# A change to a kernel

A Trainium2 kernel in raw Bass. Each change is traced through the code before it is run; then its result is given, and at the end why.

## The inputs

From the reference program:

~~~python
D_MODEL = 1024
BATCH = 1
SEQ = 512
DEPTH = 1
GDN_H = 4
GDN_DK = 128
GDN_DV = 128
GDN_W = GDN_H * GDN_DV
CONV_W = 4
CHUNK = 64
SB_H = 4
SB_D = 128
SB_W = SB_H * SB_D
Q_BLOCK = 128
MEM_H = 4
MEM_D = 128
MEM_W = MEM_H * MEM_D
N_MEM = 256
N_BRANCH = 3
D_FF = 4 * D_MODEL
EPS = 1e-6
IN_SIZES = (3 * GDN_W, GDN_W, GDN_H, GDN_H, 3 * SB_W, MEM_W, N_BRANCH * D_MODEL)
D_IN = sum(IN_SIZES)
kernel_name = "hybrid_gdn_stickbreak_memxattn_gated_merge"
_drawn_inputs = setup_inputs
def setup_inputs(seed: int = 0) -> dict:
    key = jax.random.key(seed)
    ks = jax.random.split(key, 24)
    f32 = jnp.float32
    nrm = lambda k, shape, scale: jax.random.normal(k, shape, f32) * scale
    gain = lambda k, n: 1.0 + 0.02 * jax.random.normal(k, (DEPTH, n), f32)
    dt = jnp.exp(jax.random.uniform(ks[5], (DEPTH, GDN_H), f32, np.log(1e-3), np.log(1e-1)))
    return {
        "x": nrm(ks[0], (BATCH, SEQ, D_MODEL), 1.0),
        "mem": nrm(ks[1], (BATCH, N_MEM, D_MODEL), 1.0),
        "norm1_g": gain(ks[2], D_MODEL),
        "w_in": nrm(ks[3], (DEPTH, D_MODEL, D_IN), D_MODEL ** -0.5),
        "conv_w": nrm(ks[4], (DEPTH, CONV_W, 3 * GDN_W), CONV_W ** -0.5),
        "a_log": jnp.log(jax.random.uniform(ks[6], (DEPTH, GDN_H), f32, 1.0, 16.0)),
        "dt_bias": jnp.log(jnp.expm1(dt)),
        "gdn_norm_g": gain(ks[7], GDN_DV),
        "sb_q_norm_g": gain(ks[8], SB_D),
        "sb_k_norm_g": gain(ks[9], SB_D),
        "mem_norm_g": gain(ks[10], D_MODEL),
        "w_mem_kv": nrm(ks[11], (DEPTH, D_MODEL, 2 * MEM_W), D_MODEL ** -0.5),
        "mem_q_norm_g": gain(ks[12], MEM_D),
        "mem_k_norm_g": gain(ks[13], MEM_D),
        "w_br_gdn": nrm(ks[14], (DEPTH, GDN_W, D_MODEL), GDN_W ** -0.5),
        "w_br_sb": nrm(ks[15], (DEPTH, SB_W, D_MODEL), SB_W ** -0.5),
        "w_br_mem": nrm(ks[16], (DEPTH, MEM_W, D_MODEL), MEM_W ** -0.5),
        "w_o": nrm(ks[17], (DEPTH, D_MODEL, D_MODEL), D_MODEL ** -0.5),
        "norm2_g": gain(ks[18], D_MODEL),
        "w_up": nrm(ks[19], (DEPTH, D_MODEL, D_FF), D_MODEL ** -0.5),
        "w_down": nrm(ks[20], (DEPTH, D_FF, D_MODEL), D_FF ** -0.5),
    }
def setup_inputs(seed=0):
    import zlib
    import numpy as np
    out = dict(_drawn_inputs(seed))
    spreads = {}
    factors = {'norm1_g': 4.036,
     'gdn_norm_g': 21.83,
     'sb_q_norm_g': 32.046,
     'sb_k_norm_g': 27.096,
     'mem_norm_g': 8.0,
     'mem_q_norm_g': 8.0,
     'mem_k_norm_g': 8.0,
     'norm2_g': 12.304}
    for name, (base, spread) in spreads.items():
        noise = np.random.default_rng([zlib.crc32(name.encode()), seed]).standard_normal(out[name].shape)
        drawn = base * np.exp(spread * noise) if base else spread * noise
        out[name] = __import__('jax').numpy.asarray(drawn.astype(out[name].dtype))
    for name, factor in factors.items():
        out[name] = (out[name] * factor).astype(out[name].dtype)
    return out
~~~

## The kernel

This version passes the check below. Parts that the changes do not touch are left out, as marked.

~~~python
import numpy as np
import concourse.bass as bass
from concourse import mybir
from contextlib import ExitStack
def hybrid_layer_kernel(nc, x, mem, norm1_g, w_in, conv_w, a_log, dt_bias, gdn_norm_g, sb_q_norm_g,
                        sb_k_norm_g, mem_norm_g, w_mem_kv, mem_q_norm_g, mem_k_norm_g, w_br_gdn,
                        w_br_sb, w_br_mem, w_o, norm2_g, w_up, w_down, out):
    F32, F32R, I32 = mybir.dt.float32, mybir.dt.float32r, mybir.dt.int32
    ALU, ACT, AX = mybir.AluOpType, mybir.ActivationFunctionType, mybir.AxisListType
    P = 128
    SEQ, D = x.shape[1], x.shape[2]
    N_MEM = mem.shape[1]
    H, DH, CHUNK = 4, 128, 64
    HW = H * DH
    EPS = 1e-6
    TT, KT = SEQ // P, D // P
    MT = N_MEM // P
    FF = w_up.shape[2]
    KU = 2
    KH = 4
    SLOTS = 4
    UW = 512
    QUARTERS = FF // D
    SCALE = float(DH) ** -0.5
    MASKED = -1e30
    CONV = conv_w.shape[1]
    C_GDN, C_Z = 0, 3 * HW
    C_AB = C_Z + HW
# ... lines 29 to 31 left out
    win = w_in[0].rearrange("(t p) n -> p t n", p=P)
    wkv = w_mem_kv[0].rearrange("(t p) n -> p t n", p=P)
    wbr = [w[0].rearrange("(t p) n -> p t n", p=P) for w in (w_br_sb, w_br_mem, w_br_gdn)]
    wo = w_o[0].rearrange("(t p) n -> p t n", p=P)
# ... lines 36 to 45 stand in the diff
    stage("sbv", 0, win, C_SB + 2 * HW, "AA", KT, TT, kt0=(0, KH))
    stage("memq", 0, win, C_MEMQ, "AA", KT, TT, kt0=(0, KH))
    stage("memk", 0, wkv, 0, "BB", KT, MT, kt0=(0, KH))
# ... lines 49 to 55 stand in the diff
    for br in range(3):
        for half in range(2):
            stage("gate", 2 * br + half, win, C_GATE + GATE_OF[br] * D + half * UW, "AA", KT, TT, kt0=(0, KH))
            stage("branch", 2 * br + half, wbr[br], half * UW, "B", H, TT, kt0=(BR_KT0[br],))
    for half in range(2):
# ... lines 61 to 70 stand in the diff
    LOOP_GROUPS = 4
    LOOP_UNITS = LOOP_GROUPS * GU
    LOOP_PIECES = LOOP_UNITS * TT
    TIMELINE = []
    placed = [0]
    def pieces_of(stage_name, i):
        return [n for n, p in enumerate(PIECES)
# ... lines 78 to 84 stand in the diff
    def dense_to(stage_name, i=0):
# ... lines 86 to 110 stand in the diff
        dense(5)
        step("sb_suffix", h)
        dense(4)
        step("sb_out", h)
        dense(2)
    dense_to("conv", 2)
    for part in (1, 0, 2):
# ... lines 118 to 127 stand in the diff
    for h in range(H):
        if h + 1 < H:
            step("mem_scores", h + 1)
        dense(2)
        step("mem_T", h)
        dense(2)
# ... lines 134 to 154 stand in the diff
            elif name == "gdn_oT":
                if t == 2:
                    assert placed[0] > max(pieces_of("branch", 1))
# ... lines 158 to 162 left out
    limit[0] = len(PIECES)
# ... lines 164 to 182 left out
    with ctx:
        def sb(name, shape, dt=F32):
            return ctx.enter_context(nc.sbuf_tensor(name, shape, dt))
        w_raw = sb("w_raw", [P, SLOTS, KU * UW])
        w_hi = sb("w_hi", [P, SLOTS, KU * UW], F32R)
# ... lines 188 to 192 left out
        slab_S = sb("slab_S", [P, 12, UW])
        slab_C = sb("slab_C", [P, 12, UW])
        slab_M = sb("slab_M", [P, 8, UW])
        slab_Z = sb("slab_Z", [P, TT, UW])
        work = sb("work", [P, 8, UW])
# ... lines 198 to 203 left out
        ident, neg_ones, tri_inc, tri_after, neg_tri, neg_big = (mats[:, i, :] for i in range(6))
        lvl = [mats[:, 6 + i, :] for i in range(6)]
        small = sb("small", [P, 440])
        used = [0]
# ... lines 208 to 220 stand in the diff
        beta = cols(TT * H).rearrange("p (t c) -> p t c", c=H)
        gcum = cols(TT * H).rearrange("p (t c) -> p t c", c=H)
        eg = cols(TT * H).rearrange("p (t c) -> p t c", c=H)
        e2 = cols(TT * H).rearrange("p (t c) -> p t c", c=H)
# ... lines 225 to 229 left out
        banks = [ctx.enter_context(nc.psum_tensor(f"sum{i}", [P, UW], F32)) for i in range(TT)]
        pa = [ctx.enter_context(nc.psum_tensor(f"mixer{i}", [P, UW], F32)) for i in range(4)]
        def heads_of(ap):
            return ap.rearrange("p (h d) -> p h d", h=H)
        def per_head(c):
            return c.unsqueeze(2).to_broadcast([P, H, DH])
# ... lines 236 to 244 stand in the diff
            sb_scored sb_abs sb_exp sb_ln sb_soft sb_summed sb_att sb_oT sb_hi sb_ready
            tanh_done silu_done qk_squared qk_summed qk_read factors_ready
# ... lines 247 to 253 left out
        S = {n: ctx.enter_context(nc.semaphore(n)) for n in names}
        raw_landed = [ctx.enter_context(nc.semaphore(f"raw_landed{i}")) for i in range(SLOTS)]
        bank_free = [ctx.enter_context(nc.semaphore(f"bank_free{i}")) for i in range(TT)]
        block = ctx.enter_context(nc.Block())
        def wait_emptied(eng, name, i, j):
            bank, use = EMPTIED[name, i, j]
            eng.wait_ge(bank_free[bank], use)
        def wait_mixed(eng, i, j):
            if i < 2:
                wait_emptied(eng, "branch", i, j)
            else:
# ... lines 265 to 270 stand in the diff
        def held(places, half, part, cols=slice(None)):
            buf, kt = places[half]
            return buf[:, part, kt:kt + KH, cols]
        HEADS = ([(sbq_T, t, g_sbq) for t in range(TT)] + [(sbk_T, t, g_sbk) for t in range(TT)] +
# ... lines 275 to 282 left out
        (g_kbg, g_decayed, g_lower, g_at, g_eg, g_state, g_Tt, g_T, g_X, g_C0, g_C1, g_wT, g_vnew, g_o,
         g_sq) = [heads_of(slab_M[:, i, :]) for i in range(8)] + [heads_of(work[:, i, :]) for i in range(7)]
        g_C = [g_C0, g_C1]
        def conv_tile(part, t):
# ... lines 287 to 293 stand in the diff
                sp.wait_ge(S["w_ready"], freed)
            sp.dma_start(w_raw[:, u % SLOTS, 0:kts * width].rearrange("p (t n) -> p t n", t=kts), src)\
              .then_inc(raw_landed[u % SLOTS], 16)
        @block.sync
        def _(sp):
# ... lines 299 to 311 stand in the diff
                    for t in range(TT):
                        sp.dma_start(norm_source(t), x[0, t * P:(t + 1) * P, :].rearrange("p (a n) -> p a n", a=2))\
                          .then_inc(S["x_again"], 16)
                load(sp, u, UNITS[u]["src"], u - SLOTS + 1)
            with sp.Fori(0, QUARTERS) as q:
                for n in range(LOOP_UNITS):
                    group, k = n // GU, KU * (n % GU)
                    if group < 2:
                        src = wup[:, k:k + KU, bass.ds(q * D + group * UW, UW)]
                    else:
                        src = wdown[:, bass.ds(q * KT + k, KU), (group - 2) * UW:(group - 1) * UW]
                    load(sp, NU + n, src, NU + n - SLOTS + 1 + q * LOOP_UNITS)
            for half in range(2):
                for t in range(TT):
                    sp.wait_ge(bank_free[t], BANK_USES[t] + (QUARTERS - 1) * LOOP_GROUPS + 3 + half)
                    sp.dma_start(out[0, t * P:(t + 1) * P, half * UW:(half + 1) * UW], slab_C[:, 2 * t + half, :])\
                      .then_inc(S["stored"], 16)
            sp.wait_ge(S["stored"], 16 * 2 * TT)
        @block.gpsimd
        def _(pool):
            sel = [0]
            def then(ins):
                sel[0] += 1
                ins.then_inc(S["masks_step"], 1)
                pool.wait_ge(S["masks_step"], sel[0])
            def blocks(dst, size, value):
                v = dst.rearrange("p (b s) -> p b s", s=size)
                then(pool.memset(dst, value))
                then(pool.affine_select(out=v, in_=v, compare_op=ALU.is_ge, fill=0.0, base=0,
                                        pattern=[[-size, P // size], [0, size]], channel_multiplier=1))
                then(pool.affine_select(out=v, in_=v, compare_op=ALU.is_ge, fill=0.0, base=size - 1,
                                        pattern=[[size, P // size], [0, size]], channel_multiplier=-1))
# ... lines 344 to 374 stand in the diff
        @block.tensor
        def _(pe):
# ... lines 377 to 381 left out
            def weights(slot, n, a, b):
                v = [w[:, slot, 0:n] for w in (w_hi, w_lo)]
                return [w[:, a:b] for w in v]
# ... lines 385 to 391 stand in the diff
                    pe.wait_ge(bank_free[p["bank"]], p["use"] - 1)
                if unit["stage"] == "sbq" and unit["first"]:
                    pe.wait_ge(S["act_ready"], 2 * (j + 1))
                if unit["stage"] == "memk" and p["opens_unit"]:
                    pe.wait_ge(S["act_ready"], 2 * (TT + MT))
                if unit["stage"] == "branch" and p["opens_unit"]:
                    pe.wait_ge(S[("sb_ready", "ms_ready", "g_ready")[unit["i"] // 2]], H)
# ... lines 399 to 407 stand in the diff
                        last = product(banks[p["bank"]][:, :], a, w, opens, closes)
                    else:
# ... lines 410 to 412 left out
            def four(dst, lhs, rhs, transpose=False):
                for h in range(H):
                    if transpose:
                        last = pe.transpose(dst[:, h, :], lhs[:, h, :], ident)
                    else:
                        last = pe.matmul(dst[:, h, :], lhs[:, h, :], rhs[:, h, :], start=True, stop=True)
                return last
            pe.wait_ge(S["ident_ready"], 1)
            for what, *i in TIMELINE:
                if what == "dense":
# ... lines 423 to 432 stand in the diff
                        for k in range(KH):
                            last = pe.transpose(pah[2 * (n % 2) + half][:, k, :], xn[:, half, k * P:(k + 1) * P], ident)
                        last.then_inc(S["norm_T_done"], 1)
                elif what == "heads_T":
                    m = i[0]
                    pe.wait_ge(S["head_scaled"], m + 1)
                    if m < 4:
# ... lines 440 to 446 stand in the diff
                    pe.wait_ge(S["masks_ready"], 1)
                    pe.wait_ge(S["head_ready"], 3 * TT + MT)
# ... lines 449 to 466 left out
                elif what == "sb_out":
                    h = i[0]
                    pe.wait_ge(S["sb_att"], 3 * (h + 1))
                    for j in range(TT):
                        wait_emptied(pe, "sbv", 0, j)
# ... lines 472 to 510 left out
                elif what == "mem_T":
# ... lines 512 to 518 left out
                    for m in range(MT):
                        for t in range(TT):
                            first = (t % 2) * N_MEM + m * P
# ... lines 522 to 531 left out
                elif what == "gdn_gram":
# ... lines 533 to 544 left out
                    four(pah[0], kT, kT).then_inc(S["g_grams"], 1)
# ... lines 546 to 550 left out
                elif what == "inv_T":
                    t = i[0]
                    pe.wait_ge(S["i_Tt"], 6 * t + 1)
                    four(pah[2], g_Tt, None, transpose=True).then_inc(S["i_T"], 1)
                elif what == "inv_X":
# ... lines 556 to 558 left out
                    four(pah[0], g_C[n % 2], g_T).then_inc(S["i_X"], 1)
                elif what == "inv_P":
                    t, n = i
                    pe.wait_ge(S["i_X_copied"], 5 * t + n + 1)
                    pe.wait_ge(S["i_Tt"], 6 * t + n + 1)
                    if n + 1 < len(LEVELS):
# ... lines 565 to 575 stand in the diff
                    pe.wait_ge(S["g_k_scaled"], t + 1)
                    four(pah[3], conv_tile(2, t), None, transpose=True).then_inc(S["g_vT_done"], 1)
                elif what == "gdn_uw":
                    t = i[0]
                    pe.wait_ge(S["i_Tt"], 6 * (t + 1))
                    pe.wait_ge(S["g_v_scaled"], t + 1)
                    four(pah[2], g_kbg, g_Tt).then_inc(S["g_uw"], 1)
# ... lines 583 to 604 left out
                elif what == "gdn_update":
# ... lines 606 to 613 left out
                        last = pe.matmul(pah[1][r, h, :], g_at[r, h, r], g_vnew[r, h, :], start=False, stop=True,
                                         skip_group_check=True)
# ... lines 616 to 622 stand in the diff
                    n = half * TT + t
                    wait_mixed(pe, 4 + half, t)
                    if n >= 4:
                        pe.wait_ge(S["mixT_ready"], n - 3)
                    else:
                        pe.wait_ge(S["g_ready"], TT)
# ... lines 629 to 642 left out
            with pe.Fori(0, QUARTERS) as q:
                for n in range(LOOP_UNITS):
# ... lines 645 to 648 left out
                    if group == 2:
                        pe.wait_ge(S["up_ready"], KU * (kp + 1) + q * KT)
                    for j in range(TT):
                        if kp == 0:
                            pe.wait_ge(bank_free[j], BANK_USES[j] + group + q * LOOP_GROUPS)
# ... lines 654 to 666 left out
        def _(act):
            at, order = [0], [0]
            def link(ins):
# ... lines 670 to 685 stand in the diff
                act.wait_ge(S["piece_done"], p["done"])
# ... lines 687 to 703 stand in the diff
                elif name == "ab":
                    act.activation(work[:, 6, :], src, ACT.Copy).then_inc(bank_free[bank], 1)
                elif name == "z":
                    act.activation(slab_Z[:, j, :], src, ACT.Tanh, scale=0.5).then_inc(S["z_tanh"], 1)
                elif name == "gate":
# ... lines 709 to 712 left out
                    act.activation(gate_t[:, j, :], src, ACT.Tanh, scale=0.5).then_inc(bank_free[bank], 1)
            def high_part(u, n, landed, freed):
                slot = u % SLOTS
                act.wait_ge(raw_landed[slot], landed)
                if freed is not None:
                    act.wait_ge(S["piece_done"], freed)
# ... lines 719 to 752 stand in the diff
                    dst, t, gain = HEADS[m]
                    if m == 0:
                        act.wait_ge(S["gain_scaled"], 1)
                    act.wait_ge(S["head_T_done"], m + 1)
                    act.activation(dst[:, :, t * P:(t + 1) * P], pah[m % 4], ACT.Copy, scale=gain)\
                       .then_inc(S["head_ready"], 1)
                elif what == "sb_scores":
# ... lines 760 to 765 left out
                    act.activation(sb_exps, sb_exps, ACT.Exp, scale=-1.0).then_inc(S["sb_exp"], 1)
# ... lines 767 to 788 left out
                elif what == "silu":
# ... lines 790 to 793 left out
                    act.activation(slab_S[:, n * H:(n + 1) * H, :], slab_C[:, part * H:(part + 1) * H, :], ACT.Tanh,
                                   scale=0.5).then_inc(S["tanh_done"], 1)
# ... lines 796 to 897 left out
            def quarter(q, units):
                ahead = SLOTS - 1
# ... lines 900 to 914 left out
        def _(dve):
            at, order = [0], [0]
            def link(ins):
                order[0] += 1
                ins.then_inc(S["dve_order"], 1)
                dve.wait_ge(S["dve_order"], order[0])
            def rsqrt(dst, src, mult, add, v=None, a=None, src_read=None):
                n = src.shape[1]
                if v is None:
                    v, a = nt_v[:, 0:n], nt_a[:, 0:n]
                link(dve.tensor_scalar(v, src, mult, add, ALU.mult, ALU.add))
                if src_read is not None:
                    dve.sem_inc(src_read, 1)
                link(dve.tensor_scalar(a.bitcast(I32), v.bitcast(I32), 1, None, ALU.logical_shift_right))
                link(dve.tensor_scalar(dst.bitcast(I32), a.bitcast(I32), -1.0, float(0x5F3759DF), ALU.mult, ALU.add))
                for _ in range(3):
                    link(dve.tensor_tensor(a, dst, dst, ALU.mult))
                    link(dve.scalar_tensor_tensor(out=a, in0=a, scalar=-0.5, in1=v, op0=ALU.mult, op1=ALU.mult))
                    link(dve.scalar_tensor_tensor(out=dst, in0=a, scalar=1.5, in1=dst, op0=ALU.add, op1=ALU.mult))
            def evacuate(p):
                unit, j, bank = UNITS[p["unit"]], p["j"], p["bank"]
                name, src = unit["stage"], banks[p["bank"]]
# ... lines 937 to 954 stand in the diff
                        ins = dve.scalar_tensor_tensor(out=y[:, tap:], in0=src[:, 0:SEQ - tap], scalar=w,
                                                       in1=y[:, tap:], op0=ALU.mult, op1=ALU.add)
                        if tap < CONV - 1:
                            link(ins)
                    ins.then_inc(bank_free[bank], 1)
                elif name == "z":
                    z = slab_Z[:, j, :]
                    dve.wait_ge(S["z_tanh"], j + 1)
                    dve.scalar_tensor_tensor(out=z, in0=z, scalar=1.0, in1=src[:, :], op0=ALU.add, op1=ALU.mult)\
                       .then_inc(bank_free[bank], 1)
                elif name == "branch":
                    mix = slab_S[:, 2 * j + unit["i"] % 2, :]
                    dve.wait_ge(S["piece_done"], p["done"])
                    wait_emptied(dve, "gate", unit["i"], j)
                    dst = mix if unit["i"] < 2 else gate_t[:, j, :]
                    ins = dve.scalar_tensor_tensor(out=dst, in0=gate_t[:, j, :], scalar=1.0, in1=src[:, :],
                                                   op0=ALU.add, op1=ALU.mult)
                    ins.then_inc(bank_free[bank], 1)
                    if unit["i"] >= 2:
                        dve.wait_ge(bank_free[bank], p["use"])
                        dve.tensor_tensor(mix, mix, gate_t[:, j, :], ALU.add).then_inc(S["mixed"], 1)
                elif name == "wo":
                    dve.wait_ge(S["piece_done"], p["done"])
                    dve.wait_ge(S["x_again"], 16 * TT)
# ... lines 979 to 987 stand in the diff
                        p = PIECES[at[0]]
                        at[0] += 1
# ... lines 990 to 1013 stand in the diff
                    h = i[0]
                    widths = ((0, SEQ), (1, SEQ - P), (2, SEQ - P))
# ... lines 1016 to 1022 left out
                elif what == "sb_out":
                    h = i[0]
                    dve.wait_ge(S["sb_hi"], h + 1)
                    dve.tensor_tensor(act_B[:, 1, h, :], pa[3][:, :], act_B[:, 0, h, :].bitcast(F32), ALU.subtract)\
# ... lines 1027 to 1032 stand in the diff
                    dve.wait_ge(S["ab_ln"], 1)
                    link(dve.scalar_tensor_tensor(out=glog, in0=tg, scalar=0.0, in1=gcum, op0=ALU.max, op1=ALU.add))
                    dve.scalar_tensor_tensor(out=glog, in0=glog, scalar=-1.0,
# ... lines 1036 to 1039 left out
                elif what == "decay_sums":
                    dve.wait_ge(S["decay_sums"], 1)
# ... lines 1042 to 1065 left out
                elif what == "mem_scores":
# ... lines 1067 to 1070 left out
                    top, total = mx[h % 2], rs[h % 2]
                    for n in range(TT // 2):
                        dve.reduce_max(total[:, 2 * n:2 * n + 2], pa[n][:, :].rearrange("p (t m) -> p t m", m=N_MEM),
                                       axis=AX.X).then_inc(S["ms_top"], 1)
# ... lines 1075 to 1086 left out
                elif what == "gdn_gram":
# ... lines 1088 to 1092 left out
                    for h in range(H):
                        ins = dve.tensor_scalar(g_decayed[:, h, :], pah[3][:, h, :], gcum[:, t, h:h + 1], 0.0,
# ... lines 1095 to 1097 left out
                    for h in range(H):
                        ins = dve.scalar_tensor_tensor(out=g_decayed[:, h, :], in0=g_decayed[:, h, :],
# ... lines 1100 to 1136 left out
                    dve.tensor_tensor(g_Tt, g_Tt, pah[1], ALU.subtract).then_inc(S["i_Tt"], 1)
# ... lines 1138 to 1154 left out
                    dve.tensor_tensor(z, g_o, z, ALU.mult).then_inc(S["g_o_scaled"], 1)
# ... lines 1156 to 1210 left out
def kernel(**inputs):
# ... lines 1212 to 1215 left out
    for name in _INS:
        a = np.ascontiguousarray(inputs[name])
        arrays[f"in_{name}"] = a
        args.append(nc.dram_tensor(f"in_{name}", a.shape, mybir.dt.from_np(a.dtype), kind="ExternalInput").ap())
    shape = arrays["in_x"].shape
    args.append(nc.dram_tensor("layer_out", shape, mybir.dt.float32, kind="ExternalOutput").ap())
    hybrid_layer_kernel(nc, *args)
    return run_bass_kernel_spmd(nc, [arrays], core_ids=[0]).results[0]["layer_out"]
~~~

## The check

Each version is built for the chip and then run in the instruction-level simulator with its race detector on. The run must end, and the outputs must be finite and agree with the reference within bounds. A version can fail by a data race, a semaphore race, a deadlock, NaN or inf, wrong values, a read of memory that it has not written, or a refusal by the build. The simulator fills memory that was never written with NaN and refuses most reads of bytes that still belong to an earlier tile. The race detector takes semaphore waits and drains, with what follows from them, as order. Queue order serves between TensorE's matmuls and transposes, except in the row-tile case below; on another engine it does not order a compute instruction's write after an earlier compute instruction's read, whatever the distance. It also counts as data races, when nothing orders them, two engines on one PSUM bank and 32-partition quadrant, reads included; two matmuls from different row tiles of one tiling mode into one bank and quadrant; and two Pool instructions in which different Q7 cores both read or both write the same 16 partitions, the cores being counted from each operand's start partition. A wait on an engine's compute instruction covers its earlier compute instructions. Most reads of SBUF or PSUM bytes last written under another tensor's name are refused, padding included.

## Change 1, to the kernel above

~~~diff
--- before.py
+++ after.py
@@ -36,10 +36,10 @@
     wup = w_up[0].rearrange("(t p) n -> p t n", p=P)
     wdown = w_down[0].rearrange("(t p) n -> p t n", p=P)
     UNITS = []
-    def stage(name, i, w, col, act, kts, tiles, kind="tok", bank0=0, kt0=(0, 0), width=UW):
-        for n, k in enumerate(range(0, kts, KU)):
-            UNITS.append(dict(stage=name, i=i, src=w[:, k:k + KU, col:col + width], act=act[k // KH], kt0=kt0[k // KH] + k % KH,
-                              first=n == 0, last=k + KU == kts, kind=kind,
+    def stage(name, i, w, col, act, kts, tiles, kind="tok", bank0=0, kt0=(0, 0), width=UW, ku=KU):
+        for n, k in enumerate(range(0, kts, ku)):
+            UNITS.append(dict(stage=name, i=i, src=w[:, k:k + ku, col:col + width], act=act[k // KH], kt0=kt0[k // KH] + k % KH,
+                              first=n == 0, last=k + ku == kts, kind=kind,
                               outs=[(bank0 + j, j) for j in range(tiles)]))
     stage("sbq", 0, win, C_SB, "AA", KT, TT, kt0=(0, KH))
     stage("sbk", 0, win, C_SB + HW, "AA", KT, TT, kt0=(0, KH))
@@ -49,7 +49,7 @@
     stage("memv", 0, wkv, HW, "BB", KT, MT, bank0=MT, kt0=(0, KH))
     for part in range(3):
         stage("conv", part, win, C_GDN + part * HW, "AA", KT, H, kind="chan", kt0=(0, KH))
-    stage("ab", 0, win, C_AB, "AA", KT, 1, kind="chan", kt0=(0, KH), width=P)
+    stage("ab", 0, win, C_AB, "AA", KT, 1, kind="chan", kt0=(0, KH), width=P, ku=KT)
     stage("z", 0, win, C_Z, "AA", KT, TT, kt0=(0, KH))
     GATE_OF = (1, 2, 0)
     BR_KT0 = (0, H, 0)
@@ -61,10 +61,15 @@
         stage("wo", half, wo, half * UW, "BA", KT, TT, kt0=(KH, 0))
     NU = len(UNITS)
     PIECES, BANK_USES = [], [0] * TT
-    for u, unit in enumerate(UNITS):
-        for n, (bank, j) in enumerate(unit["outs"]):
-            BANK_USES[bank] += unit["first"]
-            PIECES.append(dict(unit=u, bank=bank, j=j, opens_unit=n == 0, use=BANK_USES[bank], done=len(PIECES) + 1))
+    order = [(u, n) for n in range(TT) for u in range(2)]
+    order += [(u, n) for u in range(2, NU) for n in range(len(UNITS[u]["outs"]))]
+    for u, n in order:
+        unit = UNITS[u]
+        bank, j = unit["outs"][n]
+        BANK_USES[bank] += unit["first"]
+        ahead = [u] * (n == 0) if u > 2 or u == 0 else [1, 2] * (u == 2 and n == 0)
+        PIECES.append(dict(unit=u, bank=bank, j=j, opens_unit=n == 0, use=BANK_USES[bank], done=len(PIECES) + 1,
+                           ahead=ahead))
         unit["done"] = len(PIECES)
     EMPTIED = {(UNITS[p["unit"]]["stage"], UNITS[p["unit"]]["i"], p["j"]): (p["bank"], p["use"]) for p in PIECES}
     GU = KT // KU
@@ -78,7 +83,7 @@
                 if (UNITS[p["unit"]]["stage"], UNITS[p["unit"]]["i"]) == (stage_name, i)]
     limit = [min(pieces_of("branch", 4))]
     def dense(n):
-        n = min(n, limit[0] - placed[0])
+        n = max(0, min(n, limit[0] - placed[0]))
         placed[0] += n
         if n:
             TIMELINE.append(("dense", n))
@@ -86,25 +91,32 @@
         dense(max(pieces_of(stage_name, i)) + 1 - placed[0])
     def step(name, *i):
         TIMELINE.append((name, *i))
-    for i in range(TT):
-        step("norm", i)
-        if i:
-            step("norm_T", i - 1)
-    step("norm_T", TT - 1)
+    step("params")
+    step("norm", 0, 1)
+    step("norm_T", 0)
+    step("norm", 1, 2)
+    step("norm_T", 1)
+    dense(2)
+    step("norm", 2, 4)
+    step("norm_T", 2)
+    dense(2)
+    step("norm_T", 3)
+    dense(2 * TT)
+    step("norm", TT, TT + MT)
+    dense(3)
+    for i in range(TT, TT + MT):
+        step("norm_T", i)
+        dense(2)
     heads = 0
-    dense(TT * 2 + 2)
-    for i in range(TT, TT + MT):
-        step("norm", i)
-        dense(1)
-        step("norm_T", i)
-        dense(1)
-    for name, tiles in (("sbq", TT), ("sbk", TT), ("sbv", 0), ("memq", TT), ("memk", MT)):
+    dense_to("sbq")
+    for name, tiles, then in (("sbq", TT, "sbk"), ("sbk", TT, "sbv"), ("memq", TT, "memk"), ("memk", MT, "memv")):
         dense_to(name)
+        dense(4 if name == "memk" else 6)
         for _ in range(tiles):
-            if name == "sbq" or name == "sbk" or name == "memq":
-                dense(2)
             step("heads_T", heads)
+            dense(1 if then.startswith("mem") else 2)
             heads += 1
+        dense_to(then)
     dense_to("memv")
     for h in range(H):
         step("sb_scores", h)
@@ -118,10 +130,10 @@
         step("silu", part)
     dense_to("ab")
     step("decay_logits")
+    dense(3)
+    step("decay_sums")
     dense(2)
     step("qk_squares")
-    dense(1)
-    step("decay_sums")
     step("mem_scores", 0)
     dense(2)
     step("qk_norms")
@@ -134,21 +146,23 @@
         step("mem_out", h)
         dense(1)
     LEVELS = [2, 4, 8, 16, 32]
-    tile_steps = [(0, "gdn_gram"), (3, "gdn_out"), (4, "gdn_oT"), (4, "inv_T")]
-    for lv in range(len(LEVELS)):
-        tile_steps.append((2, "inv_X", lv))
+    tile_steps = [(1, "gdn_gram"), (1, "gdn_out"), (5, "inv_T"), (1, "inv_X", 0), (1, "gdn_oT"), (2, "inv_P", 0)]
+    for lv in range(1, len(LEVELS)):
+        tile_steps.append((1, "inv_X", lv))
         if lv == 1:
             tile_steps.append((0, "gdn_kT"))
         if lv == 2:
             tile_steps.append((0, "gdn_vT"))
-        tile_steps.append((2, "inv_P", lv))
-    tile_steps += [(3, "gdn_uw"), (2, "gdn_read", 0), (2, "gdn_update", 0), (2, "gdn_read", 1), (2, "gdn_update", 1)]
+        tile_steps.append((1, "inv_P", lv))
+    tile_steps += [(1, "gdn_uw"), (1.5, "gdn_read", 0), (1, "gdn_update", 0), (1.5, "gdn_read", 1),
+                   (1, "gdn_update", 1)]
+    after = [(1, "gdn_gram"), (0, "gdn_out"), (5, "gdn_oT")]
     start, paced = placed[0], 0
-    total = sum(TT * s[0] for s in tile_steps) + sum(s[0] for s in tile_steps[:3])
+    total = sum(TT * s[0] for s in tile_steps) + sum(s[0] for s in after)
     for t in range(TT + 1):
-        for weight, name, *i in tile_steps if t < TT else tile_steps[:3]:
+        for weight, name, *i in tile_steps if t < TT else after:
             paced += weight
-            dense(start + (limit[0] - start) * paced // total - placed[0])
+            dense(start + int((limit[0] - start) * paced / total + 1e-6) - placed[0])
             if name == "gdn_out":
                 if t:
                     step("gdn_out", t - 1)
@@ -208,13 +222,15 @@
         def cols(n):
             used[0] += n
             return small[:, used[0] - n:used[0]]
-        g1, g2, gm = cols(KT), cols(KT), cols(KT)
+        g1, gm, g2 = cols(KT), cols(KT), cols(KT)
         g_gdn, g_sbq, g_sbk, g_mq, g_mk = cols(1), cols(1), cols(1), cols(1), cols(1)
         conv_c = cols(CONV * 3 * H).rearrange("p (w c) -> p w c", w=CONV)
+        NPAR = used[0]
+        params = small[:, 0:NPAR]
         alog, dtb = cols(H), cols(H)
-        ssx, rsx, mlp_scale = cols(TT + MT + TT), cols(2), cols(TT)
-        nt_v, nt_a = cols(8), cols(8)
-        ssh, rsh = cols(2 * H), cols(2 * H)
+        ssx, rsx, mlp_scale = cols(TT + MT + TT), cols(TT + MT), cols(TT)
+        nt_v, nt_a = cols(TT * H), cols(TT * H)
+        ssh, rsh = cols(TT * H), cols(TT * H)
         ab = cols(TT * 2 * H).rearrange("p (t c) -> p t c", c=2 * H)
         tg = cols(TT * H).rearrange("p (t c) -> p t c", c=H)
         glog = cols(TT * H).rearrange("p (t c) -> p t c", c=H)
@@ -236,9 +252,9 @@
         def all_heads(m):
             return m.unsqueeze(1).to_broadcast([P, H, P])
         names = """w_high w_ready piece_done
-            par_small par_conv masks_step ident_ready masks_ready x_landed0 x_landed1 x_landed2 x_landed3 m_landed0 m_landed1
+            par_rows par_T_done par_decay params_ready masks_step ident_ready masks_ready x_landed0 x_landed1 x_landed2 x_landed3 m_landed0 m_landed1
             x_again stored
-            norm_ss norm_scaled norm_T_done norm_gained norm_hi act_ready
+            norm_ss norm_factor norm_scaled norm_T_done norm_gained norm_hi act_ready
             gain_scaled head_scaled head_T_done head_ready
             conv_tap ab_T_done ab_tok ab_exp ab_ln glog_ready
             decay_sums decay_exps decay_tok
@@ -265,6 +281,8 @@
                 eng.wait_ge(S["mixed"], TT * (i - 2) + j + 1)
         def norm_source(i):
             return slab_C[:, 2 * i:2 * i + 2, :]
+        def norm_gained(i, half):
+            return heads_of(work[:, 4 + 2 * (i % 2) + half, :])
         def norm_dest(i, half, part):
             buf, t = (act_A, i) if i < TT else (act_B, i - TT)
             return buf[:, part, KH * half:KH * half + KH, t * P:(t + 1) * P]
@@ -287,7 +305,7 @@
             return slab_C[:, part * H:(part + 1) * H, t * P:(t + 1) * P]
         pah = [heads_of(p[:, :]) for p in pa]
         def o_bank(t):
-            return pah[1] if t < TT - 1 else pah[3]
+            return pah[3]
         def load(sp, u, src, freed):
             kts, width = src.shape[1], src.shape[2]
             if freed is not None:
@@ -299,13 +317,15 @@
             for i in range(TT):
                 sp.dma_start(norm_source(i), x[0, i * P:(i + 1) * P, :].rearrange("p (a n) -> p a n", a=2))\
                   .then_inc(S[f"x_landed{i}"], 16)
-                if i < 2:
-                    load(sp, i, UNITS[i]["src"], None)
-            for u in range(2, SLOTS):
-                load(sp, u, UNITS[u]["src"], None)
+                if i:
+                    load(sp, i - 1, UNITS[i - 1]["src"], None)
+            load(sp, TT - 1, UNITS[TT - 1]["src"], None)
             for i in range(MT):
                 sp.dma_start(norm_source(TT + i), mem[0, i * P:(i + 1) * P, :].rearrange("p (a n) -> p a n", a=2))\
                   .then_inc(S[f"m_landed{i}"], 16)
+            with nc.allow_non_contiguous_dma(reason="small parameters"):
+                for dst, src in ((alog, a_log), (dtb, dt_bias)):
+                    sp.dma_start(dst, src[0].partition_broadcast(P)).then_inc(S["par_decay"], 16)
             for u in range(SLOTS, NU):
                 if UNITS[u]["stage"] == "branch" and UNITS[u]["first"] and UNITS[u]["i"] == 5:
                     sp.wait_ge(S["g_upd"], 2 * TT)
@@ -344,31 +364,40 @@
             def triangle(dst, base, step_p, step_f, fill=0.0):
                 then(pool.affine_select(out=dst, in_=dst, compare_op=ALU.is_ge, fill=fill, base=base,
                                         pattern=[[step_f, P]], channel_multiplier=step_p))
-            blocks(ident, 1, 1.0)
+            then(pool.memset(ident, 1.0))
+            triangle(ident, 0, 1, -1)
+            triangle(ident, 0, -1, 1)
             pool.sem_inc(S["ident_ready"], 1)
-            then(pool.memset(neg_ones, -1.0))
-            then(pool.memset(neg_tri, -1.0))
-            triangle(neg_tri, 0, 1, -1)
-            then(pool.memset(neg_big, 0.0))
-            triangle(neg_big, -1, -1, 1, fill=MASKED)
-            blocks(tri_inc, CHUNK, 1.0)
-            triangle(tri_inc, 0, -1, 1)
-            blocks(tri_after, CHUNK, 1.0)
-            triangle(tri_after, -1, 1, -1)
-            for n in range(6):
-                blocks(lvl[n], 2 << n, 1.0)
-            for n in range(5, 0, -1):
-                then(pool.tensor_tensor(lvl[n], lvl[n], lvl[n - 1], ALU.subtract))
-            for n in range(6):
-                triangle(lvl[n], -1, -1, 1)
-            pool.sem_inc(S["masks_ready"], 1)
+            def masks(n):
+                if n == 0:
+                    then(pool.memset(neg_ones, -1.0))
+                    then(pool.memset(neg_tri, -1.0))
+                    triangle(neg_tri, 0, 1, -1)
+                    then(pool.memset(neg_big, 0.0))
+                    triangle(neg_big, -1, -1, 1, fill=MASKED)
+                elif n == 1:
+                    blocks(tri_inc, CHUNK, 1.0)
+                    triangle(tri_inc, 0, -1, 1)
+                    blocks(tri_after, CHUNK, 1.0)
+                    triangle(tri_after, -1, 1, -1)
+                elif n < 8:
+                    blocks(lvl[n - 2], 2 << (n - 2), 1.0)
+                elif n == 8:
+                    for m in range(5, 0, -1):
+                        then(pool.tensor_tensor(lvl[m], lvl[m], lvl[m - 1], ALU.subtract))
+                elif n == 9:
+                    for m in range(6):
+                        triangle(lvl[m], -1, -1, 1)
+                    pool.sem_inc(S["masks_ready"], 1)
             def low_part(u, n, count):
                 slot = u % SLOTS
                 pool.wait_ge(S["w_high"], count)
                 pool.tensor_tensor(w_lo[:, slot, 0:n], w_raw[:, slot, 0:n], w_hi[:, slot, 0:n].bitcast(F32),
                                    ALU.subtract).then_inc(S["w_ready"], 1)
             for u, unit in enumerate(UNITS):
-                low_part(u, KU * unit["src"].shape[2], u + 1)
+                low_part(u, unit["src"].shape[1] * unit["src"].shape[2], u + 1)
+                if u >= SLOTS - 1:
+                    masks(u - SLOTS + 1)
             with pool.Fori(0, QUARTERS) as q:
                 for n in range(LOOP_UNITS):
                     low_part(NU + n, KU * UW, NU + n + 1 + q * LOOP_UNITS)
@@ -385,7 +414,7 @@
             def piece(p):
                 unit = UNITS[p["unit"]]
                 slot, j, act = p["unit"] % SLOTS, p["j"], ACTS[unit["act"]]
-                width = unit["src"].shape[2]
+                kts, width = unit["src"].shape[1], unit["src"].shape[2]
                 if p["opens_unit"]:
                     pe.wait_ge(S["w_ready"], p["unit"] + 1)
                 if unit["first"] and p["use"] > 1:
@@ -399,9 +428,9 @@
                 if unit["stage"] == "wo":
                     half = (unit["act"], unit["kt0"] // KH) != ("B", 1)
                     pe.wait_ge(S["mixT_ready"], half * TT + j + 1)
-                for k in range(KU):
-                    w = weights(slot, KU * width, k * width, (k + 1) * width)
-                    opens, closes = unit["first"] and k == 0, unit["last"] and k == KU - 1
+                for k in range(kts):
+                    w = weights(slot, kts * width, k * width, (k + 1) * width)
+                    opens, closes = unit["first"] and k == 0, unit["last"] and k == kts - 1
                     kt = unit["kt0"] + k
                     if unit["kind"] == "tok":
                         a = [act[:, part, kt, j * P:(j + 1) * P] for part in range(2)]
@@ -423,10 +452,16 @@
                     for _ in range(i[0]):
                         piece(PIECES[at[0]])
                         at[0] += 1
+                elif what == "params":
+                    pe.wait_ge(S["par_rows"], 16 * 9)
+                    pe.transpose(pa[3][:, 0:NPAR], work[0:NPAR, 3, 0:P], ident[0:NPAR, 0:NPAR])\
+                      .then_inc(S["par_T_done"], 1)
                 elif what == "norm_T":
                     n = i[0]
                     pe.wait_ge(S["norm_scaled"], n + 1)
-                    xn = work[:, 2 * (n % 2):2 * (n % 2) + 2, :]
+                    if n == 1:
+                        pe.wait_ge(S["params_ready"], 1)
+                    xn = norm_source(n)
                     for half in range(2):
                         if n >= 2:
                             pe.wait_ge(S["norm_gained"], 2 * (n - 2) + half + 1)
@@ -440,7 +475,7 @@
                         pe.wait_ge(S["norm_gained"], 2 * (TT + MT))
                     else:
                         pe.wait_ge(S["head_ready"], m - 3)
-                    four(pah[m % 4], heads_of(work[:, 6 + m % 2, :]), None, transpose=True)\
+                    four(pah[m % 4], heads_of(work[:, m % 4, :]), None, transpose=True)\
                         .then_inc(S["head_T_done"], 1)
                 elif what == "sb_scores":
                     h = i[0]
@@ -565,11 +600,11 @@
                         four(pah[2], g_Tt, g_X).then_inc(S["i_Pt"], 1)
                     if t and n == 0:
                         pe.wait_ge(S["g_o_scaled"], t)
-                        if t > 1:
-                            pe.wait_ge(S["g_ready"], t - 1)
                     four(pah[1], g_X, g_Tt).then_inc(S["i_P"], 1)
                 elif what == "gdn_kT":
                     t = i[0]
+                    if t > 1:
+                        pe.wait_ge(S["g_ready"], t - 1)
                     four(pah[3], conv_tile(1, t), None, transpose=True).then_inc(S["g_kT_done"], 1)
                 elif what == "gdn_vT":
                     t = i[0]
@@ -616,7 +651,11 @@
                     last.then_inc(S["g_o_sum"], 1)
                 elif what == "gdn_oT":
                     t = i[0]
-                    pe.wait_ge(S["g_o_scaled"], min(t + 2, TT))
+                    pe.wait_ge(S["g_o_scaled"], t + 1)
+                    if t < TT - 2:
+                        pe.wait_ge(S["i_Tt"], 6 * (t + 2) + 1)
+                    elif t == TT - 1:
+                        pe.wait_ge(S["g_ready"], TT - 1)
                     four(o_bank(t), heads_of(slab_Z[:, t, :]), None, transpose=True).then_inc(S["g_oT"], 1)
                 elif what == "mix_T":
                     half, t = i
@@ -670,16 +709,13 @@
                 order[0] += 1
                 ins.then_inc(S["act_order"], 1)
                 act.wait_ge(S["act_order"], order[0])
-            with nc.allow_non_contiguous_dma(reason="small parameters"):
-                for dst, src in ((g1, norm1_g), (gm, mem_norm_g), (g2, norm2_g)):
-                    act.dma_start(dst, src[0].rearrange("(t p) -> p t", p=P)).then_inc(S["par_small"], 16)
-                for dst, src in ((g_gdn, gdn_norm_g), (g_sbq, sb_q_norm_g), (g_sbk, sb_k_norm_g),
-                                 (g_mq, mem_q_norm_g), (g_mk, mem_k_norm_g)):
-                    act.dma_start(dst, src[0].rearrange("(p a) -> p a", a=1)).then_inc(S["par_small"], 16)
-                for dst, src in ((alog, a_log), (dtb, dt_bias)):
-                    act.dma_start(dst, src[0].partition_broadcast(P)).then_inc(S["par_small"], 16)
-                for w in range(CONV):
-                    act.dma_start(conv_c[:, w, :], conv_w[0, w].rearrange("(c p) -> p c", p=P)).then_inc(S["par_conv"], 16)
+            row = 0
+            for src in (norm1_g, mem_norm_g, norm2_g, gdn_norm_g, sb_q_norm_g, sb_k_norm_g, mem_q_norm_g,
+                        mem_k_norm_g, conv_w):
+                src = src[0].rearrange("w (c p) -> (w c) p", p=P) if src is conv_w else\
+                    src[0].rearrange("(t p) -> t p", p=P)
+                act.dma_start(work[row:row + src.shape[0], 3, 0:P], src).then_inc(S["par_rows"], 16)
+                row += src.shape[0]
             def evacuate(p):
                 unit, j, bank = UNITS[p["unit"]], p["j"], p["bank"]
                 name = unit["stage"]
@@ -687,17 +723,17 @@
                 src = banks[bank][:, :]
                 if name in HEAD_STAGE:
                     m = HEAD_STAGE[name] + j
-                    if m >= 2:
-                        act.wait_ge(S["head_scaled"], m - 1)
-                    act.activation(slab_Z[:, m % 2, :], src, ACT.Copy)
-                    act.activation(slab_Z[:, 2 + m % 2, :], src, ACT.Square).then_inc(bank_free[bank], 1)
+                    if m >= 4:
+                        act.wait_ge(S["head_T_done"], m - 3)
+                    else:
+                        act.wait_ge(S["params_ready"], 1)
+                    act.activation(work[:, m % 4, :], src, ACT.Copy)
+                    act.activation(slab_Z[:, m % 4, :], src, ACT.Square).then_inc(bank_free[bank], 1)
                 elif name == "sbv":
                     act.activation(sb_v[:, j, :], src, ACT.Copy).then_inc(bank_free[bank], 1)
                 elif name == "memv":
                     act.activation(mem_v[:, j, :], src, ACT.Copy).then_inc(bank_free[bank], 1)
                 elif name == "conv":
-                    if unit["i"] == 0 and j == 0:
-                        act.wait_ge(S["par_conv"], 16 * CONV)
                     act.activation(slab_C[:, unit["i"] * H + j, :], src, ACT.Copy,
                                    scale=conv_c[:, CONV - 1, unit["i"] * H + j:unit["i"] * H + j + 1])\
                        .then_inc(S["conv_tap"], 1)
@@ -719,34 +755,33 @@
                 act.activation(w_hi[:, slot, 0:n], w_raw[:, slot, 0:n], ACT.Copy).then_inc(S["w_high"], 1)
             def high_part_ahead(u):
                 u += SLOTS - 1
-                n = KU * UNITS[u]["src"].shape[2] if u < NU else KU * UW
+                n = UNITS[u]["src"].shape[1] * UNITS[u]["src"].shape[2] if u < NU else KU * UW
                 high_part(u, n, 16 * (u // SLOTS + 1), UNITS[u - SLOTS]["done"] if u >= SLOTS else None)
             for what, *i in TIMELINE:
                 if what == "dense":
                     for _ in range(i[0]):
                         p = PIECES[at[0]]
                         at[0] += 1
-                        if p["opens_unit"]:
-                            high_part_ahead(p["unit"])
+                        for u in p["ahead"]:
+                            high_part_ahead(u)
                         if UNITS[p["unit"]]["last"]:
                             evacuate(p)
                 elif what == "norm":
-                    n = i[0]
-                    if n < TT:
-                        act.wait_ge(S[f"x_landed{n}"], 16)
-                    else:
-                        act.wait_ge(S[f"m_landed{n - TT}"], 16)
-                    if n >= 2:
-                        act.wait_ge(S["norm_T_done"], 2 * (n - 1))
-                    act.activation(work[:, 2 * (n % 2):2 * (n % 2) + 2, :], norm_source(n), ACT.Square,
-                                   accum_out=ssx[:, n:n + 1]).then_inc(S["norm_ss"], 1)
-                    if n < SLOTS - 1:
-                        high_part_ahead(n - SLOTS + 1)
+                    for n in range(*i):
+                        act.wait_ge(S[f"x_landed{n}" if n < TT else f"m_landed{n - TT}"], 16)
+                        act.activation(slab_S[:, 2 * n:2 * n + 2, :], norm_source(n), ACT.Square,
+                                       accum_out=ssx[:, n:n + 1]).then_inc(S["norm_ss"], 1)
+                    if i[0] < SLOTS - 1:
+                        high_part_ahead(i[0] - SLOTS + 1)
+                    for n in range(*i):
+                        act.wait_ge(S["norm_factor"], n + 1)
+                        act.activation(norm_source(n), norm_source(n), ACT.Copy, scale=rsx[:, n:n + 1])\
+                           .then_inc(S["norm_scaled"], 1)
                 elif what == "norm_T":
                     n = i[0]
                     for half in range(2):
                         act.wait_ge(S["norm_gained"], 2 * n + half + 1)
-                        act.activation(norm_dest(n, half, 0), heads_of(work[:, 4 + half, :]), ACT.Copy)\
+                        act.activation(norm_dest(n, half, 0), norm_gained(n, half), ACT.Copy)\
                            .then_inc(S["norm_hi"], 1)
                 elif what == "heads_T":
                     m = i[0]
@@ -937,18 +972,17 @@
                 if name in HEAD_STAGE:
                     m = HEAD_STAGE[name] + j
                     wait_emptied(dve, name, 0, j)
-                    ss, r = ssh[:, 0:H], rsh[:, 0:H]
-                    link(dve.reduce_sum(ss, heads_of(slab_Z[:, 2 + m % 2, :]), axis=AX.X))
-                    rsqrt(r, ss, 1.0 / DH, EPS)
-                    if m >= 2:
-                        dve.wait_ge(S["head_T_done"], m - 1)
-                    dve.tensor_tensor(heads_of(work[:, 6 + m % 2, :]), heads_of(slab_Z[:, m % 2, :]), per_head(r),
-                                      ALU.mult).then_inc(S["head_scaled"], 1)
+                    ins = dve.reduce_sum(ssh[:, j * H:(j + 1) * H], heads_of(slab_Z[:, m % 4, :]), axis=AX.X)
+                    if (j + 1) * P == (SEQ if name != "memk" else N_MEM):
+                        link(ins)
+                        rsqrt(rsh[:, 0:(j + 1) * H], ssh[:, 0:(j + 1) * H], 1.0 / DH, EPS)
+                        for n in range(j + 1):
+                            copy = heads_of(work[:, (m - j + n) % 4, :])
+                            dve.tensor_tensor(copy, copy, per_head(rsh[:, n * H:(n + 1) * H]), ALU.mult)\
+                               .then_inc(S["head_scaled"], 1)
                 elif name == "conv":
                     c = unit["i"] * H + j
                     y = slab_C[:, c, :]
-                    if c == 0:
-                        dve.wait_ge(S["par_conv"], 16 * CONV)
                     dve.wait_ge(S["conv_tap"], c + 1)
                     for tap in range(1, CONV):
                         w = conv_c[:, CONV - 1 - tap, c:c + 1]
@@ -979,9 +1013,6 @@
                     x1 = slab_C[:, 2 * j + unit["i"], :]
                     dve.scalar_tensor_tensor(out=x1, in0=src[:, :], scalar=0.5, in1=x1, op0=ALU.mult, op1=ALU.add)\
                        .then_inc(bank_free[bank], 1)
-            dve.wait_ge(S["par_small"], 160)
-            link(dve.tensor_scalar(g_sbq, g_sbq, SCALE, None, ALU.mult))
-            dve.tensor_scalar(g_mq, g_mq, SCALE, None, ALU.mult).then_inc(S["gain_scaled"], 1)
             for what, *i in TIMELINE:
                 if what == "dense":
                     for _ in range(i[0]):
@@ -990,24 +1021,28 @@
                         if UNITS[p["unit"]]["last"]:
                             evacuate(p)
                 elif what == "norm":
-                    n = i[0]
-                    dve.wait_ge(S["norm_ss"], n + 1)
-                    r = rsx[:, n % 2:n % 2 + 1]
-                    rsqrt(r, ssx[:, n:n + 1], 1.0 / D, EPS)
-                    dve.tensor_scalar(work[:, 2 * (n % 2):2 * (n % 2) + 2, :], norm_source(n), r, None, ALU.mult)\
-                       .then_inc(S["norm_scaled"], 1)
+                    dve.wait_ge(S["norm_ss"], i[1])
+                    rsqrt(rsx[:, i[0]:i[1]], ssx[:, i[0]:i[1]], 1.0 / D, EPS)
+                    dve.sem_inc(S["norm_factor"], i[1] - i[0])
                 elif what == "norm_T":
                     n = i[0]
+                    if n == 0:
+                        dve.wait_ge(S["par_T_done"], 1)
+                        dve.tensor_copy(params, pa[3][:, 0:NPAR]).then_inc(S["params_ready"], 1)
+                        dve.wait_ge(S["params_ready"], 1)
+                        dve.tensor_scalar(g_sbq, g_sbq, SCALE, None, ALU.mult)
+                        dve.tensor_scalar(g_mq, g_mq, SCALE, None, ALU.mult).then_inc(S["gain_scaled"], 1)
                     gain = g1 if n < TT else gm
                     for half in range(2):
                         dve.wait_ge(S["norm_T_done"], 2 * n + half + 1)
-                        if n:
-                            dve.wait_ge(S["act_ready"], 2 * n + half - 1)
-                        dve.tensor_tensor(heads_of(work[:, 4 + half, :]), pah[2 * (n % 2) + half],
+                        if n > 1:
+                            dve.wait_ge(S["act_ready"], 2 * (n - 2) + half + 1)
+                        dve.tensor_tensor(norm_gained(n, half), pah[2 * (n % 2) + half],
                                           gain[:, KH * half:KH * half + KH].unsqueeze(2).to_broadcast([P, KH, P]),
                                           ALU.mult).then_inc(S["norm_gained"], 1)
+                    for half in range(2):
                         dve.wait_ge(S["norm_hi"], 2 * n + half + 1)
-                        dve.tensor_tensor(norm_dest(n, half, 1), heads_of(work[:, 4 + half, :]),
+                        dve.tensor_tensor(norm_dest(n, half, 1), norm_gained(n, half),
                                           norm_dest(n, half, 0).bitcast(F32), ALU.subtract)\
                            .then_inc(S["act_ready"], 1)
                 elif what == "sb_scores":
@@ -1027,6 +1062,7 @@
                        .then_inc(S["sb_ready"], 1)
                 elif what == "decay_logits":
                     dve.wait_ge(S["ab_T_done"], 1)
+                    dve.wait_ge(S["par_decay"], 32)
                     link(dve.tensor_copy(ab, pa[0][:, :].rearrange("p (t c) -> p t c", c=P)[:, :, 0:2 * H]))
                     dve.tensor_tensor(tg, ab[:, :, 0:H], dtb.unsqueeze(1).to_broadcast([P, TT, H]), ALU.add)\
                        .then_inc(S["ab_tok"], 1)
~~~

### Trace

1. The diff, hunk by hunk:
- `stage` gains `ku`; "ab" becomes one unit of 8 k-tiles, width 128.
- `PIECES` interleaves units 0 and 1 and gains `ahead`.
- `dense` is clamped at 0; the opening `TIMELINE`, head steps, decay steps and `tile_steps` are reordered.
- `small` is laid out again: `params`, wider `rsx`, `nt_v`, `nt_a`, `ssh`, `rsh`.
- Semaphores `par_small`, `par_conv` go; `par_rows`, `par_T_done`, `par_decay`, `params_ready`, `norm_factor` come.
- `norm_gained(i, half)` alternates in `work` 4..7; `o_bank` is always `pah[3]`.
- Sync: x and weight loads reordered, decay parameters added.
- Pool: `ident` built by two triangles; `masks(n)` spread between calls of `low_part`.
- PE: `kts` per unit, a `params` transpose, new sources for norm and heads, moved `g_ready` waits, new `gdn_oT` waits.
- ACT: parameter rows by DMA, head copies in `work` 0..3, `ahead` loop, norm over a range.
- DVE: batched head factors, norm factors, `params` copy, `par_decay` wait.

2. `ku=KT` for "ab": 8*128 = 1024 = `KU * UW`, so the slot holds it. Act is A, `kt0` is 0, so `kt` runs 0..7, and `opens`/`closes` use `kts`. `low_part` and `high_part_ahead` both take the size from `src.shape`. Consistent.

3. Piece order. `order` begins (0,0),(1,0),(0,1),(1,1),...,(0,3),(1,3), then unit 2. Unit 0 gets `done` 7, unit 1 gets 8. Per bank, unit 0 precedes unit 1, so accumulation order holds. `ahead` is [0] for (0,0), [] for all of unit 1, [1, 2] for (2,0), and [u] for the first piece of each later unit. Since `high_part_ahead` adds 3, these give unit 3 at piece (0,0), and units 4 and 5 at piece (2,0). Units 4 and 5 wait for `piece_done` 7 and 8, which earlier pieces supply. No cycle there.

4. Do the high parts still come in the order Pool expects? Pool runs `low_part(u, ..., u + 1)`, which does `pool.wait_ge(S["w_high"], count)`. Unit 2 therefore waits for `w_high` 3, and this means unit 2 only if ACT issues the high parts as 0, 1, 2, 3. The ACT program in the new `TIMELINE`:
- `norm 0 1`: `i[0]` = 0, `high_part_ahead(-3)` gives unit 0, `w_high` 1.
- `norm_T 0`, then `norm 1 2`: `high_part_ahead(-2)` gives unit 1, `w_high` 2.
- `norm_T 1`, then `dense(2)`: pieces (0,0) and (1,0). Piece (0,0) has `ahead` [0], so `high_part_ahead(0)` gives unit 3. It waits only for `raw_landed[3]`, writes `w_hi` slot 3, and takes `w_high` to 3.
- `norm 2 4`: two squares of 1024 elements, then `if i[0] < SLOTS - 1` with 2 < 3, `high_part_ahead(-1)`: unit 2, `w_high` 4.

The order is 0, 1, 3, 2. The old timeline ran norm 0, 1, 2 before any dense piece, so it was 0, 1, 2, 3.

5. What follows on Pool. After `low_part(1)`, `low_part(2)` passes at `w_high` 3, which unit 3's copy gave. It reads `w_raw` slot 2 and `w_hi` slot 2. The DMA into `w_raw` slot 2 signals `raw_landed[2]`, and ACT has waited on `raw_landed[0]`, `[1]` and `[3]` only. Sync issues load 2 before load 3, but the Trainium skill's DMA page says two DMAs are not ordered by their queue and only the full completion count gives order. So Pool's read of `w_raw` slot 2 has no wait on `raw_landed[2]` ahead of it.

6. The same miscount on `w_hi`: ACT's write of `w_hi` slot 2 comes after the two squares of `norm 2 4`, and nothing orders Pool's read behind it. Could another wait close this? Pool's only waits here are `w_high` and its own `masks_step`, and `masks` starts only at u = 3. PE's `w_ready` lies downstream of Pool. Nothing closes it. Slot 2 of `w_hi` has had no earlier writer, so an early Pool read would also take NaN into `w_lo`, and unit 2 would multiply with it.

7. Pool's backlog does not provide order either: being late would only hide the bad value. The missing edge remains on every schedule.

8. Other places. Parameter rows: 8+8+8+5+48 = 77, in the order g1, gm, g2, five single columns, conv, matching `cols`. There are nine DMAs, and PE waits for `16 * 9`. The transpose writes `pa[3]`; norm_T 1, its next writer, waits for `params_ready`. DVE waits for the same before scaling gains. The reuse of `work` 3 by head copy m = 3 is behind ACT's `params_ready` wait. Closed.

9. Norm. DVE waits for `norm_ss` up to `i[1]`, which ACT reaches before it waits for `norm_factor`, so the range 2..4 does not lock. `sem_inc` follows a linked `rsqrt`. `norm_gained` uses tiles 4..7; reuse at n = 2 waits for `act_ready` 1 and 2, whose subtractions follow ACT's copies through `norm_hi`. Closed.

10. Masks: n runs 0..9 at u = 3..12, with `masks_ready` after unit 12; the first printed waiter comes after memv, later than that. `lvl` 0..5 are filled at n = 2..7 before the subtractions at n = 8. No cycle.

11. Heads: four copies in `work` 0..3, and copy m waits for `head_T_done` m-3. The scaling runs at the last tile of a stage, after which four transposes are placed. The square's `slab_Z[:, m % 4]` is read by the DVE reduction; ACT's reuse at m+4 waits for `head_T_done` m+1, which follows `head_scaled` and hence the linked reduction. Closed. In the tail, `gdn_out` and `gdn_oT` both use `pah[3]`, with the new `g_o_scaled`, `i_Tt` and `g_ready` waits; parts of those steps are left out.

12. Weighing. The `w_high` miscount needs no luck: Pool's `low_part(2)` is released by unit 3's high part, with no edge to ACT's write of `w_hi` slot 2. The NaN from unwritten `w_hi` depends on timing and on the same read, while the unordered accesses exist on every schedule. The forecast is a data race during the first weight units, with NaN as the next most likely report.

Verdict before the run: it fails with a data race (chance of passing: 4 in 100).

### Result

The version read memory that it had not written, or went out of bounds.

~~~text
RuntimeError: Attempt to read data for sbuf tensor w_hi (id: 7) accessed memory that's uninitialized
~~~

## Trying a fix

Steps 4 to 6 found this fault. The uninitialized `w_hi` in the message fits slot 2: unit 3's copy raises `w_high` to 3 and releases `low_part(2)`. Unit 3's high part has to follow unit 2's, and piece (0,1), after `norm 2 4`, gives that place.

~~~diff
--- before.py
+++ after.py
@@ -68,5 +68,5 @@
         bank, j = unit["outs"][n]
         BANK_USES[bank] += unit["first"]
-        ahead = [u] * (n == 0) if u > 2 or u == 0 else [1, 2] * (u == 2 and n == 0)
+        ahead = [u] * (n == (u == 0)) if u > 2 or u == 0 else [1, 2] * (u == 2 and n == 0)
         PIECES.append(dict(unit=u, bank=bank, j=j, opens_unit=n == 0, use=BANK_USES[bank], done=len(PIECES) + 1,
                            ahead=ahead))
~~~

ACT now issues the high parts of units 0, 1, 2, 3 and then 4, 5, so each count of `w_high` means the unit that Pool reads. Unit 3 waits only for `raw_landed[3]`, whose load sync issues without a wait, and it still comes before piece (2,0), so no cycle arises. The remaining risk is a second fault in the regrouped tail around `pah[3]` or in left-out aliases of `slab_S`; the printed waits there look complete. Chance of passing: 84 in 100.

The patched version passed the check.

The run confirms that starting unit 3's high part at piece (0,1) is enough for the check; it was not run on a chip. The patch cures the fault, since each `w_high` count again names the unit that Pool reads. It keeps the interleaved pieces and gives up only the early start of unit 3's copy, ahead of the squares of `norm 2 4`. Moving the first `dense(2)` behind `norm 2 4` was another place.

## Why change 1 failed

The rule comes from the check: most reads of memory not yet written are refused, as this one of `w_hi` was. `low_part` counts high parts, not slots, so a count protects a slot only while ACT's order equals Pool's unit order; the old timeline kept that order by running three norm steps before any piece. A chip could be harmed: nothing orders Pool's read after ACT's write, and an early read forms a wrong `w_lo` from old bytes.

The trace in hindsight. Steps 4 to 6 found the cause; step 12 ranked its symptoms wrongly. Step 6 noted that "Slot 2 of `w_hi` has had no earlier writer", yet carried it on only as NaN in `w_lo`, and step 12 made NaN "the next most likely report". The check lists "a read of memory that it has not written" as its own failure, and the run ended with a refusal at a read.

Step 12 also assumed, without checking, that the race is reported ahead of that refusal. What made the uninitialised read likely was printed: ACT runs two 1024-element squares between units 3 and 2, while Pool has no masks before u = 3.

In the patched version ACT also waits for `raw_landed[2]` before `w_high` reaches 3.

Step 11's "four transposes" is two for memk. Step 11 also puts `gdn_out` on `pah[3]`, which the print does not bear out: the matmul that raises `g_o_sum` writes `pah[1]`, and only `gdn_oT`, through `o_bank`, is shown there with `pah[3]`.

To carry over. When a change reorders producers that share one counting semaphore, list the new increment order and check that each count still implies that the slot its waiter reads has been written. If that slot has had no earlier writer, weigh an uninitialised read beside a race, and more so where the printed work lets the reader arrive first.
